# A change to a kernel

A Trainium2 kernel in raw Bass. Each change is traced through the code before it is run; then its result is given, and at the end why.

## The inputs

From the reference program:

~~~python
D_MODEL = 1024
BATCH = 1
SEQ = 1024
DEPTH = 1
DEC_BATCH = 8
DEC_SEQ = 8
PAST_LEN = 1024
PAGE_SIZE = 128
D_CONV = D_MODEL // 2
CONV_WIDTH = 3
N_HEADS = 8
HEAD_DIM = 64
D_ATT = N_HEADS * HEAD_DIM
D_FF = 4 * D_MODEL
Q_BLOCK = 128
RMS_EPS = 1e-6
SB_BIAS_INIT = -8.0
SPLIT_POINTS = (D_CONV, 2 * D_CONV, 3 * D_CONV,
                3 * D_CONV + D_ATT, 3 * D_CONV + 2 * D_ATT, 3 * D_CONV + 3 * D_ATT,
                3 * D_CONV + 3 * D_ATT + D_MODEL)
D_IN = 3 * D_CONV + 3 * D_ATT + 2 * D_MODEL
kernel_name = "hybrid_shortconv_stickbreaking_step"
_drawn_inputs = setup_inputs
def setup_inputs(seed: int = 0) -> dict:
    key = jax.random.key(seed)
    ks = jax.random.split(key, 20)
    n_pages = PAST_LEN // PAGE_SIZE
    n_used = DEC_BATCH * n_pages
    n_pool = n_used + n_used // 4
    f32 = jnp.float32
    x_prompt = jax.random.normal(ks[0], (BATCH, SEQ, D_MODEL), f32)
    x_sample = jax.random.normal(ks[1], (DEC_BATCH, DEC_SEQ, D_MODEL), f32)
    cache_k = jax.random.normal(ks[2], (DEPTH, n_pool, PAGE_SIZE, N_HEADS, HEAD_DIM), f32)
    cache_v = jax.random.normal(ks[3], (DEPTH, n_pool, PAGE_SIZE, N_HEADS, HEAD_DIM), f32)
    state_conv = jax.random.normal(ks[4], (DEPTH, DEC_BATCH, CONV_WIDTH - 1, D_CONV), f32)
    page_table = jax.random.permutation(ks[5], n_pool)[:n_used].astype(jnp.int32).reshape(DEC_BATCH, n_pages)
    norm1_w = 1.0 + 0.02 * jax.random.normal(ks[6], (DEPTH, D_MODEL), f32)
    w_in = jax.random.normal(ks[7], (DEPTH, D_MODEL, D_IN), f32) * D_MODEL ** -0.5
    conv_w = jax.random.normal(ks[8], (DEPTH, CONV_WIDTH, D_CONV), f32) * CONV_WIDTH ** -0.5
    w_proj_conv = jax.random.normal(ks[9], (DEPTH, D_CONV, D_MODEL), f32) * D_CONV ** -0.5
    w_proj_attn = jax.random.normal(ks[10], (DEPTH, D_ATT, D_MODEL), f32) * D_ATT ** -0.5
    att_bias = SB_BIAS_INIT + 0.1 * jax.random.normal(ks[16], (DEPTH, N_HEADS), f32)
    w_out = jax.random.normal(ks[11], (DEPTH, D_MODEL, D_MODEL), f32) * D_MODEL ** -0.5
    norm2_w = 1.0 + 0.02 * jax.random.normal(ks[12], (DEPTH, D_MODEL), f32)
    w_up = jax.random.normal(ks[13], (DEPTH, D_MODEL, D_FF), f32) * D_MODEL ** -0.5
    w_down = jax.random.normal(ks[14], (DEPTH, D_FF, D_MODEL), f32) * D_FF ** -0.5
    norm_f_w = 1.0 + 0.02 * jax.random.normal(ks[15], (D_MODEL,), f32)
    return {"x_prompt": x_prompt, "x_sample": x_sample, "cache_k": cache_k, "cache_v": cache_v,
            "state_conv": state_conv, "page_table": page_table, "norm1_w": norm1_w, "w_in": w_in,
            "conv_w": conv_w, "w_proj_conv": w_proj_conv, "w_proj_attn": w_proj_attn,
            "att_bias": att_bias, "w_out": w_out,
            "norm2_w": norm2_w, "w_up": w_up, "w_down": w_down, "norm_f_w": norm_f_w}
def setup_inputs(seed=0):
    import zlib
    import numpy as np
    out = dict(_drawn_inputs(seed))
    spreads = {}
    factors = {'cache_k': 5.94,
     'cache_v': 4.694,
     'w_proj_attn': 4.687,
     'att_bias': 8.0,
     'norm2_w': 3.39,
     'norm_f_w': 2.846}
    for name, (base, spread) in spreads.items():
        noise = np.random.default_rng([zlib.crc32(name.encode()), seed]).standard_normal(out[name].shape)
        drawn = base * np.exp(spread * noise) if base else spread * noise
        out[name] = __import__('jax').numpy.asarray(drawn.astype(out[name].dtype))
    for name, factor in factors.items():
        out[name] = (out[name] * factor).astype(out[name].dtype)
    return out
~~~

## The kernel

This version passes the check below. Parts that the changes do not touch are left out, as marked.

~~~python
from contextlib import ExitStack
import collections
import itertools
import concourse.bass as bass
from concourse import mybir
F32 = mybir.dt.float32
F32R = mybir.dt.float32r
I32 = mybir.dt.int32
ALU = mybir.AluOpType
ACT = mybir.ActivationFunctionType
P = 128
EPS = 1e-6
Z_MAX = 40.0
MASKED = -1e30
Q, K, V, C, U, B = range(6)
GRAN = 4
N_CONST = 2
N_COLS_IN = 6
N_IDENT, N_EARLY, N_STEPS = 2, 5, 78
CONV_STEPS = 7
def ds(start, size):
    return bass.ds(start, size)
def hybrid_layer(nc, x_prompt, x_sample, cache_k, cache_v, state_conv, page_table, norm1_w, w_in, conv_w,
                 w_proj_conv, w_proj_attn, att_bias, w_out, norm2_w, w_up, w_down, norm_f_w,
                 y_prompt, y_sample, k_prompt, v_prompt, conv_prompt, k_sample, v_sample, conv_sample):
    _, SEQ, D = x_prompt.shape
    NSEQ, NEW, _ = x_sample.shape
    _, N_POOL, PAGE, NH, HD = cache_k.shape
    N_PAGES = page_table.shape[1]
    DC = state_conv.shape[3]
    D_FF = w_up.shape[2]
    SMP = NSEQ * NEW
    NTOK = SEQ + SMP
    KT = D // P
    NB = SEQ // P
    NPAIR = NH * HD // P
    PAST = N_PAGES * PAGE
    KEYS = PAST + SMP
    NQ = D_FF // D
    NITER = NSEQ // 2
    assert PAGE == P and 2 * HD == P and DC == NPAIR * P and NB == 8 and PAST == 8 * P and 2 * NEW * NSEQ == P
    CH = [(0, 364), (364, 728), (728, NTOK)]
    COL = {Q: 3 * DC, K: 3 * DC + D // 2, V: 3 * DC + D, C: DC, U: 2 * DC, B: 0}
# ... lines 44 to 50 left out
    kv_out = {K: (k_prompt.rearrange("o b a p h d -> p (o b a) (h d)"), k_sample.rearrange("o b t h d -> (o b t) (h d)")),
# ... lines 52 to 59 left out
    with ctx:
# ... lines 61 to 78 left out
        AT_CW = NPAIR * N_OLD
        AT_W2 = AT_CW + 3 * NPAIR
        N_COL = AT_W2 + KT
        cols = place("cols", [P, N_COL - AT_CW], F32)
        w2c = cols[:, AT_W2 - AT_CW:AT_W2 - AT_CW + KT]
# ... lines 84 to 90 left out
        WIDE = KT * NTOK
# ... lines 92 to 95 left out
        HW = SEQ + 2 * SMP
        r1l = r1 + 4 * KT * HW
        assert KT * (HW + SEQ) == 2 * WIDE
        mh, ml = place("mh", [P, KT * HW], F32R, r1), place("ml", [P, KT * SEQ], F32R, r1l)
        hh, hl = place("hh", [P, KT * HW], F32R, r1), place("hl", [P, KT * SEQ], F32R, r1l)
        r3 = cursor[0]
        br = place("br", [P, WIDE], F32)
# ... lines 103 to 105 left out
        qd = [place(f"qd{h}", [P, SEQ], F32R, r3 + (2 + h) * 4 * NTOK) for h in range(2)]
# ... lines 107 to 116 left out
        xn += [place(f"xn{1 + s}", [P, D], F32, r1l + (4 + s) * 4 * SEQ) for s in range(3)]
# ... lines 118 to 138 left out
        NV = 2 + SEQ + NSEQ * (2 + NEW)
        NZ, NT = 4, 2
        kx = [place("kx0", [P, NTOK], F32R)]
        vcu = place("vcu", [P, NV], F32)
        vhl = place("vhl", [P, NB * 2 * P], F32R)
        zc = [place(f"zc{s}", [P, SEQ], F32) for s in range(NZ)]
        sp = [place(f"sp{s}", [P, SEQ], F32) for s in range(2)]
# ... lines 146 to 152 left out
        qz = [place(f"qz{h}", [P, SEQ], F32R) for h in range(2)]
# ... lines 154 to 156 left out
        TILE = 4 * NEW
# ... lines 158 to 186 left out
        def sem(name, credit=0):
            s = ctx.enter_context(nc.semaphore(name))
            if credit:
                credits.append((s, credit))
            return s
# ... lines 192 to 206 left out
        evac_hi = sem("evac_hi")
        turn_full = sem("turn_full")
        turned_used = sem("turned_used")
        th_made, tl_made = sem("th_made"), sem("tl_made")
        z_full = sem("z_full")
        zc_ready = sem("zc_ready")
        exp_done, sp_made, suffix_made, arg_made, w_made = (sem(n) for n in ("exp_done", "sp_made", "suffix_made", "arg_made", "w_made"))
        stage_made = sem("stage_made")
        stage_out = [sem(f"stage_out{s}", 1) for s in range(2)]
        vh_made, v_made = sem("vh_made"), sem("v_made")
        otmp_made, o_made = sem("otmp_made"), sem("o_made")
        qs_made, ks_made = sem("qs_made"), sem("ks_made")
        cols_in, cols_turned, cols_made = sem("cols_in"), sem("cols_turned"), sem("cols_made")
        pad_made, conv_step = sem("pad_made"), sem("conv_step")
        conv_out, conv_in, qz_zero = sem("conv_out"), sem("conv_in"), sem("qz_zero")
        ends_made, ends_turned, end_rows_made, ends_out = (sem(n) for n in ("ends_made", "ends_turned", "end_rows_made", "ends_out"))
        page_in = [sem(f"page_in{s}") for s in range(4)]
        qblk_zero, qblk_made = sem("qblk_zero"), sem("qblk_made")
        s_turned = sem("s_turned")
        kct_act, kct_dve = sem("kct_act"), sem("kct_dve")
        logits_done, sums_done = sem("logits_done"), sem("sums_done")
        new_z_read, s_zc = sem("new_z_read"), sem("s_zc")
        s_exp, s_sp, s_suffix, s_arg, s_w = (sem(n) for n in ("s_exp", "s_sp", "s_suffix", "s_arg", "s_w"))
        swt_made = sem("swt_made")
        so_full, so_copied, so_made = sem("so_full"), sem("so_copied"), sem("so_made")
        gate_done, gate_free = sem("gate_done"), sem("gate_free")
        gate_out = [sem(f"gate_out{s}") for s in range(2)]
        gate_in = [sem(f"gate_in{s}") for s in range(KT)]
# ... lines 235 to 249 left out
        UNITS = 2 * NB
        UNIT = [(h, t) for top in range(NB - 1, 0, -2) for h in range(2) for t in (top, top - 1)]
        def width(u):
            return (UNIT[u][1] + 1) * P
        def groups(u):
            n = width(u) // P
            return [(a, min(a + GRAN, n)) for a in range(0, n, GRAN)]
        def has(u):
            return 0 <= u < UNITS
        def is_pair_end(u):
            return has(u) and u % 2 == 1
        order = []
        pending, pending_from = [], [0]
        def turns_of(n):
# ... lines 264 to 272 stand in the diff
                order.append(("logits", i, n + 1))
            if n <= 1:
                if n >= 0:
                    order.append(("v_copy", i, n + 1))
                if n >= 0:
                    order.append(("suffix", i, n))
                order.append(("cap", i, n + 1))
                if n >= 0:
                    order.append(("weights", i, n))
                order.append(("softplus", i, n + 1))
            else:
                if has(n) and n > 2:
                    order.append(("softplus", i, n))
                for what in turns_of(n):
                    if what == "suffix" and has(n - 1) and n > 2:
                        order.append(("suffix", i, n - 1))
                    elif what == "low" and has(n - 3):
# ... lines 290 to 302 stand in the diff
                order.extend(("av", i, n - 3, j) for j in range(len(groups(n - 3))))
            if has(n - 2):
                order.extend(("turn", i, n - 2, j) for j in range(len(groups(n - 2))))
        FIRST, LAST = 2, UNITS + 3
        TAIL = UNITS - 4
        N_SHORT = 4
        N_LATE = 8
        AHEAD = 0.95
        def work(n):
            return 4 * P + sum(width(u) for u in (n + 1, n - 1, n - 2, n - 3) if has(u))
        def nothing():
            pass
        def head_pair(i):
            dense = iter([(k, c) for k in range(6) for c in range(3)])
            late = []
            upto = TAIL - 1
# ... lines 319 to 321 left out
            def dense_halves(n):
                seen = sum(work(m) for m in range(FIRST, n + 1))
                while n >= FIRST and len(late) < 2 * N_LATE and seen * 2 * N_LATE >= (len(late) + 1) * total * AHEAD:
# ... lines 325 to 328 left out
                    if late[-1][0] == "first_half" and chunk == (B, 0):
                        pending.extend(("conv", i, w) for w in range(3))
                        pending.extend(("b_out", i, c) for c in range(3))
                        pending_from[0] = n
            if i == 0:
# ... lines 334 to 345 left out
                half_of(Q, 0, 0)
                half_of(Q, 0, 1)
                turn_block(3)
                turn_block(4)
                half_of(K, 0, 0)
                turn_block(5)
                root(6)
                half_of(K, 0, 1)
                root(7)
                half_of(Q, 1, 0)
                turn_block(6)
                root(8)
                half_of(Q, 1, 1)
                turn_block(7)
                half_of(K, 1, 0)
                turn_block(8)
                half_of(K, 1, 1)
                for k, c in ((Q, 2), (K, 2)):
# ... lines 364 to 368 left out
            else:
# ... lines 370 to 378 left out
                for n in range(TAIL, LAST + 1):
                    unit_slot(i - 1, n, next_half if n < TAIL + N_SHORT else next_halves)
# ... lines 381 to 403 left out
        for n in range(TAIL, LAST + 1):
            unit_slot(NPAIR - 1, n, gate_half_step if n < TAIL + N_SHORT else gate_chunk)
        order.append(("p1_end",))
        order.extend(("load", "k", 0, g) for g in range(GRAN))
        N_BESIDE = 2 * (LAST + 1 - TAIL) - N_SHORT
# ... lines 409 to 443 left out
        for k, after in enumerate((0, 1, 1, 2, 2, 3, 3, 4)):
# ... lines 445 to 449 left out
        for h in range(N_BESIDE, N_GATE):
            order.append(next(gate_half))
            order.extend(beside.pop(h, ()))
# ... lines 453 to 459 left out
        HIGH = [e for e in DENSE if e[1] in (Q, K)]
        high_no = {e: n for n, e in enumerate(HIGH)}
        FIRST_BANK = {Q: (0, 0, 2), K: (1, 1, 1)}
        AFTER = {(Q, 1): (Q, 0), (K, 1): (K, 0), (K, 2): (K, 1), (V, 0): (Q, 1), (V, 1): (K, 2), (V, 2): (Q, 2)}
        def dense_bank(i, k, c):
            return FIRST_BANK[k][c] if i == 0 and k in (Q, K) else c
# ... lines 466 to 476 left out
        def chunk_read(eng, i, k, c):
            if k in (V, C):
                eng.wait_ge(dense_copied, i * 6 + 3 * (k - V) + c + 1)
            else:
                eng.wait_ge(dense_free, free_no[i, k, c] + 1 + 3)
        def bank_free(eng, i, k, c):
            if i == 0 and (k, c) in AFTER:
                chunk_read(eng, 0, *AFTER[k, c])
            elif i == 0 and k in (Q, K):
                pass
            elif k == Q:
                eng.wait_ge(dense_free, i * 12 + c + 1)
            else:
                chunk_read(eng, i, k - 1, c)
        def by_dve(t):
            return t % 2 == 1
        def kct_copied(eng, j, t):
            if by_dve(t):
                eng.wait_ge(kct_dve, j * (2 * GRAN) + (t + 1) // 2)
            else:
                eng.wait_ge(kct_act, j * (2 * GRAN) + t // 2 + 1)
        def kct_free(eng, j, t):
            group = j * GRAN + t // GRAN
            if group >= 2:
                eng.wait_ge(logits_done, group - 1)
        def key_use(j):
# ... lines 503 to 508 stand in the diff
            return i % 2 * NTOK
        def b_source(k):
            at = (k + 2) % NPAIR if k < NPAIR else k
            return slice(at * NTOK, at * NTOK + (NTOK if k < NPAIR else SEQ))
        def b_sample(tile):
            return blocks(tile, NTOK)[:, NPAIR:KT, SEQ:NTOK]
        T3 = [(0, 3 * P), (3 * P, 6 * P), (6 * P, NTOK)]
        PASSES = {-1: [((6, 7, 8), (0, 1)), ((0, 1, 2), (0, 1)), ((3, 4, 5), (0, 1))],
                  NQ - 1: [((0, 1, 2), (0, 1))]}
        for g in range(NQ - 1):
            PASSES[g] = [(tuple(range(6)), (0,)), (tuple(range(6)), (1,)), ((6, 7, 8), (0, 1))]
        LAST_BLOCKS = (3, 4, 5, 8, 6, 7)
        FINAL = (0, 1, 2) + LAST_BLOCKS
        def deep(g, p):
            return 3 - len(PASSES[g][p][1])
# ... lines 524 to 544 left out
        for g in range(NQ):
            tail += [(what, g, j, c) for j in range(2 if g == 0 else 0, KT) for c in range(3) for what in ("up", "relu")]
            for p in range(len(PASSES[g])):
                tail += [("rows", g, p, q) for q in range(KT // deep(g, p))]
# ... lines 549 to 561 left out
        for e in tail:
# ... lines 563 to 572 left out
            elif e[0] == "rows":
# ... lines 574 to 577 left out
                if q == KT // deep(g, p) - 1:
# ... lines 579 to 608 left out
        def _(sp_):
# ... lines 610 to 615 left out
            def halves(w, k0, col):
                return [w[:, k0 + 4 * s:k0 + 4 * s + 4, ds(col, P)] for s in range(2)]
# ... lines 618 to 623 left out
            def store_rows(i, tile, j):
# ... lines 625 to 628 left out
                if j < 2:
                    sp_.dma_start(prompt[:, j * GRAN:(j + 1) * GRAN, ds(i * P, P)], blocks(stage[s])).then_inc(stage_out[s], 16)
                else:
                    sp_.dma_start(sample[:, ds(i * P, P)], stage[s][0:SMP, 0:P]).then_inc(stage_out[s], 16)
            def in_tile(n):
# ... lines 634 to 639 left out
                else:
                    f = n - 6 * NPAIR - 2 * KT
                    weight_tile(n % 2, [wpc[:, 0:4, ds(f * P, P)], wpa[:, 0:4, ds(f * P, P)]], n + 1)
            def page_group(j, g, src, use):
                numbers = [sp_.value_load(pages[0:1, ds(j * (2 * N_PAGES) + g * GRAN + n, 1)]) for n in range(GRAN)]
                for n, page in enumerate(numbers):
                    sp_.dma_start(cache[g][:, n * NPAIR * P:(n + 1) * NPAIR * P].rearrange("p (o n) -> p o n", o=1),
                                  src[ds(page, 1), :, :].rearrange("o p n -> p o n")).then_inc(page_in[g], 16)
# ... lines 648 to 664 left out
            in_tile(Q)
            load_x(3)
            in_tile(K)
# ... lines 668 to 677 left out
            for e in order:
                if e[0] in ("dense", "first_half") and e[3] == 0:
                    in_tile(e[1] * 6 + e[2] + 2)
                elif e[0] == "k_out":
                    store_rows(e[1], K, e[2])
                    if e[2] == 1 and 0 < e[1] <= 2:
                        chunk_read(sp_, e[1] - 1, B, 2)
                        apart(sp_)
                        sp_.dma_start(convs[e[1] - 1], br[:, home(e[1] - 1):home(e[1] - 1) + NTOK]).then_inc(conv_out, 16)
# ... lines 687 to 694 left out
                elif e[0] == "p1_end":
                    with nc.allow_non_contiguous_dma(reason="small constants"):
                        for n in range(P // NEW):
                            sp_.dma_start(bias_s[n * NEW:(n + 1) * NEW, :],
                                          att_bias[:, n // 4 * 2 + n % 2:n // 4 * 2 + n % 2 + 1].to_broadcast([NEW, 1])).then_inc(bias_in, 16)
# ... lines 700 to 702 left out
                    for i in range(2):
                        sp_.dma_start(br[:, b_source(i)], convs[i]).then_inc(conv_in, 16)
                elif e[0] == "gates_back":
                    gates_back(e[1])
                elif e[0] == "load":
                    _, what, j, g = e
                    if what == "k":
# ... lines 710 to 725 left out
            def tail_views(tile):
# ... lines 727 to 730 left out
                if deep(g, p) == 1:
                    return [w[:, row + q, ds(512 * s, 512)] for s in range(2)]
                return [w[:, row + 2 * q + s, ds(512 * PASSES[g][p][1][0], 512)] for s in range(2)]
# ... lines 734 to 765 left out
        def _(pool):
# ... lines 767 to 789 left out
            def split_lo(s, t, behind=None):
                pool.wait_ge(w_hi, t + 1)
                if behind is not None:
                    pool.wait_ge(arg_made, behind[0] * UNITS + behind[1] + 1)
# ... lines 794 to 798 left out
            def cap_of(n):
                return ones[:, n * NEW:(n + 1) * NEW]
            for m in range(P // NEW):
                n = m // 2 % 2
                cap = cap_of(n) if m in (0, 2) else cap_of(2)
                step(g.memset(cap, 0.0))
                step(g.affine_select(out=cap, in_=cap, compare_op=ALU.is_gt, fill=1.0, base=-NEW * m,
                                     pattern=[[-1, NEW]], channel_multiplier=1))
                step(g.affine_select(out=cap, in_=cap, compare_op=ALU.is_ge, fill=1.0, base=NEW - 1 + NEW * m,
                                     pattern=[[0, NEW]], channel_multiplier=-1))
                if m not in (0, 2):
                    step(g.tensor_tensor(cap_of(n), cap_of(n), cap, ALU.mult))
            step(g.tensor_scalar(ones[:, 0:2 * NEW], ones[:, 0:2 * NEW], MASKED, Z_MAX, ALU.mult, ALU.add))
            step(g.memset(new_cap[:, :], MASKED))
            for j in range(NITER):
                for n in range(2):
                    at = j * SMP + (2 * j + n) * NEW
                    step(g.tensor_copy(new_cap[:, at:at + NEW], cap_of(n)))
            step(g.memset(ones[:, :], 1.0))
# ... lines 818 to 824 stand in the diff
            for n in range(4, 6 * NPAIR):
                split(n // 2, n % 2, (dense_done, 3 * (n - 2) + 3))
                split_lo(n % 2, n, unit_before(n))
            T0 = 3 * NPAIR
            def in_tile(n, used):
                split(n // 2, n % 2, used)
                split_lo(n % 2, n, unit_before(n) if n < 2 * T0 + 2 else None)
            G0 = 2 * T0
            for t in range(2 * KT):
                in_tile(G0 + t, (dense_done, P1_DENSE - 3 + 3 * t) if t < 2 else (gate_done, 3 * (t - 1)))
            for f in range(KT):
                in_tile(G0 + 2 * KT + f, (gate_done, 6 * KT - 3 + 3 * f) if f < 2 else (proj_done, 3 * (f - 1)))
            for n in range(len(TILES)):
# ... lines 838 to 843 left out
                high, low = by_hand(n)
# ... lines 845 to 847 left out
                g.tensor_copy(high[:, :], raw[n % 3][:, :]).then_inc(w_hi, 1)
                pool.wait_ge(w_hi, 2 * T1 + n + 1)
                apart(pool)
                g.tensor_tensor(low[:, :], raw[n % 3][:, :], f32(high[:, :]), ALU.subtract).then_inc(w_split, 1)
        @block.tensor
        def _(pe):
            mm, tr = nc.tensor.matmul, nc.tensor.transpose
            def product(out, w, lo_w, ks, mov_h, mov_l, cols, first=True, last=True):
                n = len(ks)
                for a, k in enumerate(ks):
                    x = slice(k * NTOK + cols[0], k * NTOK + cols[1])
# ... lines 859 to 875 left out
            def first_product():
                out, w = bank(dense_bank(0, Q, 0), 0, width_of(0)), CH[0]
# ... lines 878 to 911 left out
            for e in order:
# ... lines 913 to 935 left out
                elif e[0] == "gate":
# ... lines 937 to 939 left out
                    if half == 0:
                        pe.wait_ge(w_split, 6 * NPAIR + t + 1 + 2)
                        if d < 2:
                            chunk_read(pe, NPAIR - 1, B, d)
# ... lines 944 to 948 left out
                elif e[0] == "first_half":
                    _, i, k, c = e
                    if (i, k, c) == (0, Q, 0):
# ... lines 952 to 955 left out
                    if i == 0 and k == Q:
                        pe.wait_ge(xl_done, -(-CH[c][1] // P))
                    if i == 0 and (k, c) == (Q, 2):
# ... lines 959 to 964 left out
                elif e[0] == "k_out":
                    tb = turn_bank(e) * 512
                    chunk_read(pe, e[1], K, 2)
# ... lines 968 to 973 left out
                elif e[0] == "v_out":
                    tb = turn_bank(e) * 512
                    chunk_read(pe, e[1], V, 1 if e[2] == 0 else 2)
                    for b in range(GRAN * e[2], min(GRAN * e[2] + GRAN, NB + 1)):
                        n = P if b < NB else SMP
                        ins = tr(ps[0:n, tb + (b % GRAN) * P:tb + (b % GRAN) * P + P], vcu[:, b * P:b * P + n], ident[:, :])
                    ins.then_inc(turn_full, 1)
                elif e[0] == "logits":
# ... lines 982 to 985 left out
                    if u == 0:
                        chunk_read(pe, i, K, 2)
# ... lines 988 to 1114 left out
            def by_rows(g, b, h, k, w, lo_w, parts="high low"):
                t = step_no[g, b, h]
                if k == 0 and "high" in parts:
# ... lines 1118 to 1122 left out
                        pe.wait_ge(gated_a, 3 * KT - 1 + (t >= 4))
                high, low = (mh, ml) if g < 0 else (hh, hl)
                out, last = step_bank(t), k == KT - 1
                hi = high[:, k * HW + b * P:k * HW + b * P + P]
                if "high" in parts:
                    mm(out, hi, w, start=k == 0, stop=False)
                    if b < NB:
                        mm(out, low[:, k * SEQ + b * P:k * SEQ + b * P + P], w, start=False, stop=False)
                if "low" in parts:
                    return mm(out, hi, lo_w, start=False, stop=last)
            for e in tail:
# ... lines 1134 to 1140 stand in the diff
                    if g < 0:
                        if p == 0:
                            pe.wait_ge(m_lo, 3 * q + 3)
                        elif q == 0:
                            pe.wait_ge(m_lo, 3 * KT)
                    elif q == 0:
                        pe.wait_ge(h_lo, h_no[g, KT - 1, PASSES[g][p][0][-1] // 3] + 1)
# ... lines 1148 to 1160 stand in the diff
                elif e[0] == "block":
                    _, b, h = e
                    if (b, h) == (LAST_BLOCKS[0], 0):
                        pe.wait_ge(h_lo, len(h_no))
                    for k in range(KT):
                        high, low = by_hand(tile_no["rows", NQ - 1, 0, k])
                        ins = by_rows(NQ - 1, b, h, k, high[:, h * 512:h * 512 + 512], low[:, h * 512:h * 512 + 512])
                    ins.then_inc(step_done, 1)
                elif e[0] == "turn_y":
                    b = e[1]
                    n = rows_in(b)
# ... lines 1172 to 1193 left out
        def _(act):
# ... lines 1195 to 1197 left out
            def root(b):
# ... lines 1199 to 1206 left out
                A(r[0:n, 1:2], r[0:n, 0:1], ACT.Sqrt, scale=1.0 / D, bias=eps[0:n, 0:1]).then_inc(x_root, 1)
            def v_copy(i, c):
                a, z = CH[c]
                act.wait_ge(dense_done, dense_no[i, V, c] + 1)
                A(vcu[:, a:z], bank(c, 0, z - a), ACT.Copy).then_inc(dense_copied, 1)
            def evac(i, k, c):
                a, z = CH[c]
                src = bank(dense_bank(i, k, c), 0, (min(z, SEQ) if k == Q else z) - a)
                if k == Q:
                    z = min(z, SEQ)
                if k == V and c:
                    return
                if k in (Q, K):
                    act.wait_ge(dense_done, dense_no[i, k, c] + 1)
                    if k == Q and i:
                        act.wait_ge(z_full, i * UNITS)
                    for h in range(2):
                        r = slice(h * HD, h * HD + HD)
                        if k == K:
                            ins = A(kx[h][r, a:z], src[r], ACT.Copy)
                        else:
                            for to in range(2):
                                ins = A(qd[h][to * HD:to * HD + HD, a:z], src[r], ACT.Copy, scale=HD ** -0.5)
# ... lines 1230 to 1233 left out
                elif k == C:
# ... lines 1235 to 1238 left out
                    A(br[:, ds(home(i) + a, z - a)], src, ACT.Copy).then_inc(dense_copied, 1)
            def gate_evac(d):
# ... lines 1241 to 1244 left out
                A(gst[t % 2][:, a:z], bank(d % 2, 0, z - a), ACT.Copy).then_inc(gate_free, 1)
# ... lines 1246 to 1250 left out
            for e in order:
# ... lines 1252 to 1255 left out
                elif e[0] == "x_block":
# ... lines 1257 to 1259 left out
                    A(blocks(xh, NTOK)[:, :, b * P:b * P + n], blocks(ps[:, at:at + D])[:, :, 0:n], ACT.Copy).then_inc(xh_done, 1)
                elif e[0] == "x_root":
                    root(e[1])
                elif e[0] == "x_end":
                    act.wait_ge(cols_turned, 1)
                    A(ends[:, 0:AT_CW], bank(ZB, 0, AT_CW), ACT.Copy).then_inc(cols_made, 1)
                    A(cols[:, :], bank(ZB, AT_CW, N_COL), ACT.Copy).then_inc(cols_made, 1)
# ... lines 1267 to 1276 left out
                elif e[0] in ("k_out", "v_out"):
# ... lines 1278 to 1285 left out
                    tb = (TURN + turn_no[e] % 2) * 512
                    A(stage[s][0:n, 0:w], ps[0:n, tb:tb + w], ACT.Copy).then_inc(stage_made, 1)
                elif e[0] == "v_copy":
                    v_copy(e[1], e[2])
                elif e[0] == "softplus":
                    _, i, u = e
                    act.wait_ge(zc_ready, i * UNITS + u + 1)
                    A(sp[u % 2][:, 0:width(u)], zc[u % NZ][:, 0:width(u)], ACT.Exp).then_inc(exp_done, 1)
                    act.wait_ge(exp_done, i * UNITS + u + 1)
                    A(sp[u % 2][:, 0:width(u)], sp[u % 2][:, 0:width(u)], ACT.Ln, bias=1.0).then_inc(sp_made, 1)
                elif e[0] == "weights":
# ... lines 1297 to 1302 stand in the diff
                    n = both_turned((i, u), j)
                    x = UNIT[u][1] % 2 * P
                    act.wait_ge(turn_full, turn_no[e] + 1)
                    if u % 2 == 0 and n >= NT:
                        act.wait_ge(turned_used, n - NT + 1)
                    A(blocks(th[n % NT], 2 * P)[:, 0:z - a, x:x + P], blocks(bank(TURN + turn_no[e] % 2, 0, (z - a) * P)),
                      ACT.Copy).then_inc(th_made, 1)
                elif e[0] == "out":
                    _, i, u = e
                    h = UNIT[u][0]
                    act.wait_ge(turned_used, av_no[("av", i, u, len(groups(u)) - 1)] + 1)
# ... lines 1314 to 1316 left out
                    A(otmp[r, :], ps[o, AVB * 512:AVB * 512 + 2 * P], ACT.Copy).then_inc(otmp_made, 1)
                elif e[0] == "p1_end":
                    p1_over(act)
                    act.wait_ge(ends_turned, 1)
                    A(end_rows[:, :], ps[0:NPAIR * N_END, 2 * 512:2 * 512 + P], ACT.Copy).then_inc(end_rows_made, 1)
# ... lines 1322 to 1326 left out
                elif e[0] == "page":
                    _, j, t = e
                    if not by_dve(t):
                        kct_free(act, j, t)
                        act.wait_ge(s_turned, s_no[e] + 1)
                        A(blocks(kct[t // GRAN % 2][:, :], 512)[:, :, t % GRAN * P:(t % GRAN + 1) * P],
                          blocks(bank(TURN + s_no[e] % 2)), ACT.Copy).then_inc(kct_act, 1)
                elif e[0] == "b_split":
# ... lines 1335 to 1340 left out
                    A(bh[:, x], br[:, b_source(k)], ACT.Copy).then_inc(b_hi, 1)
                elif e[0] == "b_split_sample":
                    act.wait_ge(so_made, 2 * NITER)
                    A(b_sample(bh), b_sample(br), ACT.Copy).then_inc(b_hi, 1)
# ... lines 1345 to 1356 left out
                elif e[0] == "s_turn_w":
# ... lines 1358 to 1361 left out
                    A(swT[0:n, t * 512:t * 512 + w], ps[0:n, tb:tb + w], ACT.Copy).then_inc(swt_made, 1)
                elif e[0] == "s_new_sum":
                    _, j, n = e
                    act.wait_ge(so_full, j * 2 + n + 1)
                    A(so[n][:, :], ps[:, SUM[n] * 512:SUM[n] * 512 + P], ACT.Copy).then_inc(so_copied, 1)
            gate_evac(6 * KT - 1)
            for f in range(KT):
                for c in range(3):
# ... lines 1370 to 1373 left out
                    A(mh[:, f * HW + a:f * HW + z], gb[2 * f % KT][:, a:z], ACT.Copy).then_inc(m_hi, 1)
            act.preload_act_table_set("sqrt_and_others")
            squares = 0
            for e in tail:
                if e[0] == "norm":
# ... lines 1379 to 1382 left out
                    if b == NB:
                        A(x[0:SMP, :], x1[SMP:P, b * D:(b + 1) * D], ACT.Copy).then_inc(low_moved, 1)
# ... lines 1385 to 1387 left out
                    A(r[0:n, 1:2], r[0:n, 0:1], ACT.Sqrt, scale=1.0 / D, bias=eps[0:n, 0:1]).then_inc(n_root, 1)
                    act.wait_ge(n_rec, place_of[b] + 1)
                    A(x[0:n, :], own, ACT.Copy, scale=r[0:n, 2:3]).then_inc(n_scaled, 1)
                elif e[0] == "turn_y":
# ... lines 1392 to 1395 left out
                    for f in range(KT):
                        ins = A(yh[:, f * NTOK + b * P:f * NTOK + b * P + n], ps[:, at + f * P:at + f * P + n], ACT.Copy,
                                scale=w2c[:, f:f + 1])
                        if f % 4 == 3:
                            ins.then_inc(y_hi, 1)
                elif e[0] == "relu":
# ... lines 1402 to 1406 left out
                    A(hh[:, j * HW + a:j * HW + z], ts_[m % 2][:, 0:z - a], ACT.Copy).then_inc(h_hi, 1)
                elif e[0] == "wf_spread":
                    act.wait_ge(wf_in, 16)
                    act.wait_ge(y_lo, 2 * (NB + 1))
                    for h in range(2):
                        A(bank(6 + h), wfb[:, h * 512:h * 512 + 512], ACT.Copy).then_inc(wf_made, 1)
                elif e[0] == "final":
# ... lines 1414 to 1416 left out
                    if b == NB:
                        A(low_rows[0:SMP, :], x1[SMP:P, b * D:(b + 1) * D], ACT.Copy).then_inc(low_moved, 1)
# ... lines 1419 to 1424 left out
                    A(r[0:n, 1:2], r[0:n, 0:1], ACT.Sqrt, scale=1.0 / D, bias=eps[0:n, 0:1]).then_inc(f_root, 1)
                elif e[0] == "final_half":
# ... lines 1427 to 1432 left out
                    if h:
                        act.wait_ge(f_squared, squares)
                        act.wait_ge(f_half, 1)
                        A(r[:, 1:2], half_sums[:, 0:1], ACT.Sqrt, scale=1.0 / D, bias=half_sums[:, 1:2]).then_inc(f_root, 1)
        @block.vector
        def _(v):
# ... lines 1439 to 1441 left out
                V_.memset(f32(qz[h])[HD - h * HD:2 * HD - h * HD, :], 0.0).then_inc(qz_zero, 1)
            v.wait_ge(const_step, N_EARLY)
            V_.tensor_tensor(fold[:, :], ident[:, 0:HD], ident[:, HD:2 * HD], ALU.add).then_inc(fold_made, 1)
            def scale_rows(b):
                n, r = (P if b < NB else SMP), stat[b]
                v.wait_ge(x_root, b + 1)
                V_.reciprocal(r[0:n, 2:3], r[0:n, 1:2]).then_inc(x_rec, 1)
                v.wait_ge(x_rec, b + 1)
                for a, z in X_PARTS[b > 0]:
                    if b == 0:
                        v.wait_ge(w1_spread, z // 512)
# ... lines 1453 to 1459 stand in the diff
                if k in (V, C, B):
                    return
                v.wait_ge(dense_done, dense_no[i, k, c] + 1)
                at = home(i)
                if k == Q:
                    e = min(z, SEQ)
                    v.wait_ge(evac_hi, high_no[i, k, c] + 1)
                    if c == 2:
                        V_.tensor_scalar(qs[:, ds(i * SMP, SMP)], src[:, e - a:z - a], HD ** -0.5, None, ALU.mult).then_inc(qs_made, 1)
                    for h in range(2):
                        r = slice(h * HD, h * HD + HD)
                        ins = V_.scalar_tensor_tensor(out=qz[h][r, a:e], in0=src[r, 0:e - a], scalar=HD ** -0.5, in1=f32(qd[h][r, a:e]),
                                                      op0=ALU.mult, op1=ALU.subtract)
                    ins.then_inc(dense_free, 1)
                elif k == K:
                    v.wait_ge(evac_hi, high_no[i, k, c] + 1)
                    if c == 2:
                        V_.tensor_copy(ks[:, ds(i * SMP, SMP)], src[:, SEQ - a:z - a]).then_inc(ks_made, 1)
# ... lines 1478 to 1481 left out
                elif k == U:
                    if c == 0:
                        v.wait_ge(turn_full, turn_no[("v_out", i, 2)] + 1)
                        V_.memset(vcu[:, 0:2], 0.0).then_inc(pad_made, 1)
                        V_.tensor_copy(vcu[:, SB:NV].rearrange("p (b x) -> p b x", x=2 + NEW)[:, :, 0:2],
                                       ends[:, ds(i * N_OLD, N_OLD)].rearrange("p (b w) -> p b w", w=2)).then_inc(pad_made, 1)
                    e = min(z, SEQ)
                    chunk_read(v, i, C, c)
                    ins = V_.tensor_tensor(vcu[:, 2 + a:2 + e], ps[:, c * 512:c * 512 + e - a], br[:, ds(at + a, e - a)], ALU.mult)
                    if c == 2:
                        ins.then_inc(conv_step, 1)
                        x = c * 512 + e - a
                        ins = V_.tensor_tensor(vcu[:, SB:NV].rearrange("p (b x) -> p b x", x=2 + NEW)[:, :, 2:2 + NEW],
                                               ps[:, x:x + SMP].rearrange("p (b t) -> p b t", t=NEW),
                                               br[:, ds(at + SEQ, SMP)].rearrange("p (b t) -> p b t", t=NEW), ALU.mult)
                    ins.then_inc(dense_free, 1)
            def b_evac(i, c):
                a, z = CH[c]
                at = home(i)
                v.wait_ge(dense_done, dense_no[i, B, c] + 1)
                if c == 0:
                    v.wait_ge(conv_step, i * CONV_STEPS + CONV_STEPS)
# ... lines 1504 to 1525 stand in the diff
                        r = slice(h * HD, h * HD + HD)
                        own = n * 2 * NEW + h * NEW
                        dst = qblk[r, n * NPAIR * TILE:(n + 1) * NPAIR * TILE].rearrange("p (w x) -> p w x", x=TILE)[:, :, own:own + NEW]
                        src = qs[r, :].rearrange("p (w x) -> p w x", x=SMP)[:, :, ds(j * (2 * NEW) + n * NEW, NEW)]
                        V_.tensor_copy(dst, src).then_inc(qblk_made, 1)
            for e in order:
                i = e[1] if len(e) > 1 else 0
                if e[0] in ("dense", "first_half"):
                    n = dense_no[e[1:]]
                    if n > 0:
                        evac(*DENSE[n - 1])
# ... lines 1537 to 1549 left out
                elif e[0] == "conv":
                    conv(i, e[2])
                elif e[0] == "cap":
# ... lines 1553 to 1557 left out
                    bias = bias_p[:, ds(i * 2 + h, 1)]
                    if W > P:
                        V_.tensor_scalar(zc[u % NZ][:, 0:W - P], ps[:, ZB * 512:ZB * 512 + W - P], bias, Z_MAX, ALU.add, ALU.min)
                    V_.scalar_tensor_tensor(out=zc[u % NZ][:, W - P:W], in0=ps[:, ZB * 512 + W - P:ZB * 512 + W], scalar=bias,
                                            in1=diag_cap[:, :], op0=ALU.add, op1=ALU.min).then_inc(zc_ready, 1)
                elif e[0] == "suffix":
# ... lines 1564 to 1567 left out
                    V_.tensor_tensor_scan(rev, rev, rev, 0.0, ALU.add, ALU.bypass).then_inc(suffix_made, 1)
                    v.wait_ge(suffix_made, i * UNITS + u + 1)
                    V_.tensor_tensor(zc[u % NZ][:, 0:W], zc[u % NZ][:, 0:W], sp[u % 2][:, 0:W], ALU.subtract).then_inc(arg_made, 1)
                elif e[0] == "low":
# ... lines 1572 to 1579 left out
                elif e[0] == "v_split":
# ... lines 1581 to 1589 left out
                    else:
                        V_.tensor_copy(vs[:, ds(i * P, P)], stage[s][0:SMP, 0:P]).then_inc(v_made, 1)
                elif e[0] == "out":
# ... lines 1593 to 1596 left out
                    V_.tensor_tensor(br[r, ds(i * NTOK + (4 * NTOK + t // 2 * (2 * P)), 2 * P)], ps[r, AVB * 512:AVB * 512 + 2 * P],
                                     otmp[r, :], ALU.add).then_inc(o_made, 1)
                elif e[0] == "p1_end":
                    p1_over(v)
                    v.wait_ge(bias_in, 16 * (P // NEW))
# ... lines 1602 to 1613 left out
                elif e[0] == "s_cap":
# ... lines 1615 to 1617 left out
                    V_.scalar_tensor_tensor(out=zs_c[:, PAST:KEYS], in0=bank(TURN + s_no[new] % 2, 0, SMP), scalar=bias_s[:, 0:1],
                                            in1=new_cap[:, ds(j * SMP, SMP)], op0=ALU.add, op1=ALU.min).then_inc(new_z_read, 1)
                    V_.tensor_scalar(zs_c[:, 0:PAST], ps[:, ZB * 512:ZB * 512 + PAST], bias_s[:, 0:1], Z_MAX,
                                     ALU.add, ALU.min).then_inc(s_zc, 1)
                    if j + 1 < NITER:
                        own_q(j + 1)
                elif e[0] == "b_split":
                    x = b_part(e[1])
                    v.wait_ge(b_hi, e[1] + 1)
                    V_.tensor_tensor(bl[:, x], br[:, b_source(e[1])], f32(bh[:, x]), ALU.subtract).then_inc(b_lo, 1)
                elif e[0] == "b_split_sample":
                    v.wait_ge(b_hi, KT + 1)
                    V_.tensor_tensor(b_sample(bl), b_sample(br), f32(b_sample(bh)), ALU.subtract).then_inc(b_lo, 1)
                elif e[0] == "s_suffix":
# ... lines 1632 to 1634 left out
                    V_.tensor_tensor_scan(rev, rev, rev, 0.0, ALU.add, ALU.bypass).then_inc(s_suffix, 1)
                    v.wait_ge(s_suffix, j + 1)
                    V_.tensor_tensor(zs_c[:, :], zs_c[:, :], sp_s[:, :], ALU.subtract).then_inc(s_arg, 1)
                elif e[0] == "s_out":
                    _, j, n = e
                    v.wait_ge(s_turned, s_no[e] + 1)
                    for h in range(2):
                        r = slice(h * HD, h * HD + HD)
                        own = n * 2 * NEW + h * NEW
                        src = bank(TURN + s_no[e] % 2, 0, P)[r, :].rearrange("p (w x) -> p w x", x=TILE)[:, :, own:own + NEW]
                        dst = blocks(br[r, :], NTOK)[:, NPAIR:2 * NPAIR, ds(j * (2 * NEW) + (SEQ + n * NEW), NEW)]
                        ins = V_.tensor_copy(dst, src)
                    ins.then_inc(so_made, 1)
            def m_low(d):
                f, (a, z) = d // 3, CH[d % 3]
                v.wait_ge(m_hi, d + 1)
                m, e = gb[2 * f % KT], min(z, SEQ)
                ins = V_.tensor_tensor(ml[:, f * SEQ + a:f * SEQ + e], m[:, a:e], f32(mh[:, f * HW + a:f * HW + e]), ALU.subtract)
# ... lines 1653 to 1655 left out
            for d in range(3 * KT):
# ... lines 1657 to 1660 left out
                V_.tensor_tensor(gc, bank(2 + 2 * (d % 2), 0, z - a), gc, ALU.mult).then_inc(gated_c, 1)
                V_.tensor_tensor(ga, bank(3 + 2 * (d % 2), 0, z - a), ga, ALU.mult).then_inc(gated_a, 1)
# ... lines 1663 to 1666 left out
                V_.tensor_tensor(gc, gc, ga, ALU.add).then_inc(m_made, 1)
            m_low(3 * KT - 1)
            V_.memset(x1[SMP:P, NB * D:], 0.0).then_inc(low_zeroed, 1)
            def add_rows(g, b, h):
# ... lines 1671 to 1676 left out
                V_.tensor_tensor(x, step_bank(step_no[g, b, h]), x, ALU.add).then_inc(step_free, 1)
            def h_low(g, j, c):
                (a, z), m = T3[c], h_no[g, j, c]
                e = min(z, SEQ)
                v.wait_ge(h_hi, m + 1)
                ins = V_.tensor_tensor(hl[:, j * SEQ + a:j * SEQ + e], ts_[m % 2][:, 0:e - a], f32(hh[:, j * HW + a:j * HW + e]), ALU.subtract)
# ... lines 1683 to 1686 left out
            def add_low(b, low, count):
                v.wait_ge(low_moved, count)
                x = x1[0:SMP, b * D:(b + 1) * D]
                V_.tensor_tensor(x, x, low, ALU.add).then_inc(low_added, 1)
            def scale_part(b, x, part_of_w):
                r = stat[b]
                V_.scalar_tensor_tensor(out=x, in0=x, scalar=r[0:rows_in(b), 2:3], in1=part_of_w, op0=ALU.mult, op1=ALU.mult).then_inc(y_made, 1)
            late_low = []
            for e in tail:
                if e[0] not in ("up", "relu") and late_low:
                    h_low(*late_low.pop())
                if e[0] == "rows":
                    _, g, p, q = e
                    if q == KT // deep(g, p) - 1:
# ... lines 1701 to 1713 left out
                elif e[0] == "turn_y":
# ... lines 1715 to 1717 left out
                    for f in range(KT):
# ... lines 1719 to 1721 left out
                        ins = V_.scalar_tensor_tensor(out=yl[:, x], in0=ps[:, at + f * P:at + f * P + n], scalar=w2c[:, f:f + 1],
                                                      in1=f32(yh[:, x]), op0=ALU.mult, op1=ALU.subtract)
                        if f % 4 == 3:
                            ins.then_inc(y_lo, 1)
                elif e[0] == "relu":
                    _, g, j, c = e
                    (a, z), m, t = T3[c], h_no[e[1:]], step_no["up", g, j, c]
                    if j == KT - 1 and late_low:
                        h_low(*late_low.pop())
# ... lines 1731 to 1734 left out
                    if late_low:
                        h_low(*late_low.pop())
# ... lines 1737 to 1749 left out
                elif e[0] == "final_half":
                    _, b, h = e
                    r = stat[b]
                    if h == 0:
                        v.wait_ge(f_squared, len(FINAL))
                        V_.tensor_scalar(half_sums[:, 1:2], r[:, 0:1], 1.0 / D, EPS, ALU.mult, ALU.add).then_inc(f_half, 1)
# ... lines 1756 to 1784 left out
~~~

## The check

Each version is built for the chip and then run in the instruction-level simulator with its race detector on. The run must end, and the outputs must be finite and agree with the reference within bounds. A version can fail by a data race, a semaphore race, a deadlock, NaN or inf, wrong values, a read of memory that it has not written, or a refusal by the build. The simulator fills memory that was never written with NaN and refuses most reads of bytes that still belong to an earlier tile. The race detector takes semaphore waits and drains, with what follows from them, as order. Queue order serves between TensorE's matmuls and transposes, except in the row-tile case below; on another engine it does not order a compute instruction's write after an earlier compute instruction's read, whatever the distance. It also counts as data races, when nothing orders them, two engines on one PSUM bank and 32-partition quadrant, reads included; two matmuls from different row tiles of one tiling mode into one bank and quadrant; and two Pool instructions in which different Q7 cores both read or both write the same 16 partitions, the cores being counted from each operand's start partition. A wait on an engine's compute instruction covers its earlier compute instructions. Most reads of SBUF or PSUM bytes last written under another tensor's name are refused, padding included.

## Change 1, to the kernel above

~~~diff
--- before.py
+++ after.py
@@ -264,9 +264,11 @@
             if n == TAIL - 2:
                 return "low", "suffix", "cap"
             if n == TAIL - 1:
+                return "cap", "low", "out", "suffix"
+            if n < TAIL:
+                return "suffix", "low", "cap"
+            if n == TAIL + 1:
                 return "cap", "suffix", "low"
-            if n < TAIL or n == TAIL + 1:
-                return "suffix", "low", "cap"
             return "low", "cap", "suffix"
         def unit_slot(i, n, fill):
             if has(n + 1):
@@ -290,13 +292,17 @@
                         order.extend(("low", i, n - 3, j) for j in range(len(groups(n - 3))))
                     elif what == "cap" and has(n + 1):
                         order.append(("cap", i, n + 1))
+                    elif what == "out":
+                        order.append(("out", i, n - 4))
                 if has(n - 1) and n > 2:
                     order.append(("weights", i, n - 1))
             if n in (1, 2, 3):
                 order.append(("v_split", i, n - 1))
             if pending and n > pending_from[0]:
                 order.append(pending.pop(0))
-            if is_pair_end(n - 4):
+                if order[-1][0] == "conv" and order[-1][2] == 0:
+                    order.append(pending.pop(0))
+            if is_pair_end(n - 4) and "out" not in turns_of(n):
                 order.append(("out", i, n - 4))
             fill()
             if is_pair_end(n - 3):
@@ -503,6 +509,11 @@
             return 0 if j == 0 else 2 * j - 1
         def value_use(j):
             return 2 * NITER - 1 if j == NITER - 1 else 2 * j + 2
+        SB = 2 + SEQ
+        def taps(i, w):
+            outs = (br[:, ds(home(i), SEQ)], br[:, ds(home(i) + SEQ, SMP)].rearrange("p (b t) -> p b t", t=NEW))
+            ins_ = (vcu[:, w:w + SEQ], vcu[:, SB:NV].rearrange("p (b x) -> p b x", x=2 + NEW)[:, :, w:w + NEW])
+            return outs, ins_, cols[:, ds(i + w * NPAIR, 1)]
         def b_part(k):
             return slice(k * NTOK, k * NTOK + (NTOK if k < NPAIR else SEQ))
         def home(i):
@@ -818,7 +829,7 @@
             for s in range(2):
                 split(1, s, (dense_done, dense_no[0, s, 2] + 1))
                 split_lo(s, 2 + s)
-            behind = {Q: (-1, 7), K: (-1, 15), U: (0, 2), B: (0, 4)}
+            behind = {Q: (-1, 7), K: (-1, 13), U: (0, 2), B: (0, 4)}
             def unit_before(n):
                 i, k = divmod(n, 6)
                 return (i + behind[k][0], behind[k][1]) if k in behind else None
@@ -1134,7 +1145,8 @@
                 if e[0] == "rows":
                     _, g, p, q = e
                     n = tile_no[e]
-                    if deep(g, p) == 1:
+                    by_parts = deep(g, p) == 1 and q < KT - 1
+                    if by_parts:
                         pe.wait_ge(w_hi, 2 * T1 + n + 1)
                     else:
                         pe.wait_ge(w_split, base + n + 1)
@@ -1148,13 +1160,13 @@
                     high, low = by_hand(n)
                     for kk in range(deep(g, p)):
                         k = q * deep(g, p) + kk
-                        for parts in (("high", "low") if deep(g, p) == 1 else ("high low",)):
+                        for parts in (("high", "low") if by_parts else ("high low",)):
                             if parts == "low":
                                 pe.wait_ge(w_split, base + n + 1)
                             for b, h in itertools.product(*PASSES[g][p]):
                                 at = (h if deep(g, p) == 1 else kk) * 512
                                 ins = by_rows(g, b, h, k, high[:, at:at + 512], low[:, at:at + 512], parts)
-                                if k == KT - 1 and "low" in parts:
+                                if k == KT - 1:
                                     ins.then_inc(step_done, 1)
                     if k < KT - 1:
                         ins.then_inc(step_done, 1)
@@ -1297,6 +1309,12 @@
                     _, i, u = e
                     act.wait_ge(arg_made, i * UNITS + u + 1)
                     A(zc[u % NZ][:, 0:width(u)], zc[u % NZ][:, 0:width(u)], ACT.Exp).then_inc(w_made, 1)
+                elif e[0] == "conv" and e[2] == 0:
+                    i = e[1]
+                    chunk_read(act, i, U, 2)
+                    act.wait_ge(conv_step, i * CONV_STEPS + 1)
+                    for out, x in zip(*taps(i, 0)[:2]):
+                        A(out, x, ACT.Copy, scale=taps(i, 0)[2]).then_inc(conv_step, 1)
                 elif e[0] == "turn":
                     _, i, u, j = e
                     a, z = groups(u)[j]
@@ -1453,7 +1471,6 @@
                     x = xr[0:n, b * D + a:b * D + z]
                     V_.scalar_tensor_tensor(out=x, in0=x, scalar=r[0:n, 2:3], in1=ps[0:n, W1_BANK * 512 + a:W1_BANK * 512 + z],
                                             op0=ALU.mult, op1=ALU.mult).then_inc(x_scaled, 1)
-            SB = 2 + SEQ
             def evac(i, k, c):
                 a, z = CH[c]
                 src = bank(dense_bank(i, k, c), 0, z - a)
@@ -1504,22 +1521,16 @@
                 V_.tensor_tensor(br[:, ds(at + a, z - a)], bank(c, 0, z - a), br[:, ds(at + a, z - a)], ALU.mult).then_inc(dense_free, 1)
             def conv(i, w):
                 if w == 0:
-                    chunk_read(v, i, U, 2)
-                    v.wait_ge(pad_made, i * 2 + 2)
-                    v.wait_ge(conv_step, i * CONV_STEPS + 1)
+                    return
+                if w == 2:
                     V_.tensor_copy(ends[:, ds(i * 2 + AT_CW, 2)], vcu[:, SEQ:SEQ + 2]).then_inc(ends_made, 1)
                     V_.tensor_copy(ends[:, ds(i * N_OLD, N_OLD)].rearrange("p (b w) -> p b w", w=2),
                                    vcu[:, SB:NV].rearrange("p (b x) -> p b x", x=2 + NEW)[:, :, NEW:NEW + 2]).then_inc(ends_made, 1)
-                wc = cols[:, ds(i + w * NPAIR, 1)]
-                outs = (br[:, ds(home(i), SEQ)], br[:, ds(home(i) + SEQ, SMP)].rearrange("p (b t) -> p b t", t=NEW))
-                ins_ = (vcu[:, w:w + SEQ], vcu[:, SB:NV].rearrange("p (b x) -> p b x", x=2 + NEW)[:, :, w:w + NEW])
+                outs, ins_, wc = taps(i, w)
                 for q in range(2):
-                    if w == 0:
-                        op = V_.tensor_scalar(outs[q], ins_[q], wc, None, ALU.mult)
-                    else:
-                        v.wait_ge(conv_step, i * CONV_STEPS + 1 + 2 * (w - 1) + q + 1)
-                        op = V_.scalar_tensor_tensor(out=outs[q], in0=ins_[q], scalar=wc, in1=outs[q], op0=ALU.mult, op1=ALU.add)
-                    op.then_inc(conv_step, 1)
+                    v.wait_ge(conv_step, i * CONV_STEPS + 1 + 2 * (w - 1) + q + 1)
+                    V_.scalar_tensor_tensor(out=outs[q], in0=ins_[q], scalar=wc, in1=outs[q], op0=ALU.mult,
+                                            op1=ALU.add).then_inc(conv_step, 1)
             def own_q(j):
                 for n in range(2):
                     for h in range(2):
~~~

### Trace

1. Hunks in the diff's order.
 - `turns_of`: slot TAIL-1 becomes "cap, low, out, suffix", and slot TAIL+1 becomes "cap, suffix, low".
 - `unit_slot`: "out" may be emitted inside the loop; a popped conv with w = 0 pulls a second pending item; the later "out" is skipped where the loop gave it.
 - `SB` and a new `taps(i, w)` stand at kernel level: views of `br`, `vcu`, `cols`.
 - `behind[K]`: unit 15 becomes 13 (Pool's wait on `arg_made`).
 - PE "rows": `by_parts` excludes q = KT-1; `step_done` condition altered.
 - ACT gains a "conv" branch for w = 0: it writes `br` from `vcu` and increments `conv_step` twice.
 - Vector drops w = 0, moves the `ends` copies to w = 2, and runs taps 1 and 2.

2. `turns_of` with "out". UNITS = 16, TAIL = 12, so slot 11 emits `("out", i, n - 4)`, which is unit 7, a pair end. Its av entries are emitted in slot 10 by `("av", i, n - 3, j)`, so the PE work precedes it. The old site is guarded by `"out" not in turns_of(n)`, so unit 7's out occurs once. Slot 13 only changes the order of cap 14, suffix 12 and low 10. For cap 14, "logits" for n+1 stands at the slot's start. Suffix 12 needs softplus 12, emitted in slot 11 or before the loop at n = 12. No cycle shows in the printed lines.

3. Pending. The list is conv 0, conv 1, conv 2, b_out 0 to 2. The first pop gives conv 0; since `order[-1][2] == 0`, conv 1 is appended immediately after it. Conv 2 follows a slot later. The list still holds five items after the first pop, so the second pop has something to take.

4. `taps`. `home` is defined a few lines below, but it is called only when the block bodies run. `NV`, `vcu`, `cols` and `br` exist. The scale `cols[:, ds(i + w * NPAIR, 1)]` is the `wc` expression of the old code. ScalarE takes a [P,1] scale operand and SBUF input and output, as the skill page "ScalarE: Activation LUTs" states. The two views have matching shapes: 1024 elements, and 8 by 8 elements.

5. Operand readiness on ACT. `chunk_read(act, i, U, 2)` waits on `dense_free`, incremented by Vector after its last U product. Vector's memset and `ends` copy into `vcu` come earlier on that engine, so the dropped `pad_made` wait is covered: a wait on an engine's compute instruction covers its earlier compute instructions. `conv_step >= i * 7 + 1` covers the prompt product. The C values in `br` were read by those same Vector products before ACT overwrites them. `cols` is written by ACT itself at "x_end", with `cols_made`; where that is waited on is left out.

6. Count of `conv_step`. Per pair: Vector's U product gives 1, ACT gives 2, Vector taps 1 and 2 give 4, a total of 7 = CONV_STEPS. The `b_evac` wait on `i * CONV_STEPS + CONV_STEPS` still names the full sum. The totals agree, but the increments now come from two engines, so their order must be checked.

7. First trip, i = 0, base value 1 after the U product. ACT issues output 0 (prompt, value to 2) and output 1 (samples, value to 3). Vector reaches conv 0, returns, and at once runs conv 1:
 - q = 0: `v.wait_ge(conv_step, 0 + 1 + 0 + 0 + 1)` = 2. This is met by ACT's output 0.
 - Vector then runs the prompt tap, which reads and writes `outs[0]`, and its `.then_inc(conv_step, 1)` adds one.
 - q = 1: the wait is for 1 + 0 + 1 + 1 = 3, intended to mean ACT's output 1.
 Can another increment make the 3? Vector's own q = 0 increment needs only the value 2. If ACT's output 1 is still in flight, the value goes 2 to 3 by Vector's tap. The wait then passes while ACT has not written `outs[1]`.

8. Does something else order them? Between conv 0 and conv 1 Vector executes nothing, because conv 0 is `return`. Conv 1 holds no wait other than those on `conv_step`; no `drain`, no second semaphore. ACT's output 1 follows output 0 on ACT without any wait on Vector. So ACT's second increment and Vector's first are unordered, and the wait for 3 can be met by either. In the old code all seven increments were Vector's own, and the count named one instruction. The prompt tap covers 1024 elements and the sample copy 64, so ACT will ordinarily finish first, but time is not order.

9. Middle and last trips. For i = 1 the values are 9 and 10, for i = 3 they are 23 and 24; the ambiguity is the same. At w = 2 the waits are 4 and 5 for i = 0. A value of 4 can only be reached by the U product, with both ACT and Vector's first tap, or by the U product, ACT's first and both Vector taps; the latter needs the ambiguous passage of step 7. The consequent data hazard, `outs[1]` read before ACT wrote it, is the same fault seen at the bytes.

10. `ends` copies at w = 2 have no wait of their own, but Vector has already passed `conv_step >= 2` in conv 1, which rests on the U evacuations. They read `vcu`, which is not rewritten by then: ACT's next `v_copy` waits on `dense_done` for a later pair, after PE waits behind B's `dense_free`, itself behind seven `conv_step`. That closes.

11. `behind[K]` at 13: Pool waits for `arg_made` of an earlier unit, a weaker and earlier condition on the same monotone Vector count. `w_hi` still guards the split's input. It serves timing only.

12. PE rows, deep 1: q = 0 to 6 issue highs after `w_hi`, lows after `w_split`. At q = 7 `by_parts` is false, so PE waits `w_split` first, and each (b, h) gets high and low in one call, ending `stop=last`, then `step_done`. For deep 2, `parts` is always "high low", so `k == KT - 1` gives the old condition. With deep 1 the last k has only one parts pass, so one increment per bank results. The count holds.

13. Weighing. The schedule, buffers, counts and PE change close. The shared counter `conv_step` does not: ACT's second increment and Vector's tap-1 increment race to satisfy Vector's wait for base+3. That ambiguity exists on every schedule as a matter of ordering, independent of times, in the first pair. The data race on the sample columns of `br` follows from it and is ranked below. The forecast is a semaphore race.

Verdict before the run: it fails with a semaphore race (chance of passing: 6 in 100).

### Result

The version failed with a semaphore race.

~~~text
SemaphoreRace: DVE (I-16551) waits for semaphore $155 conv_step >= 3, which can be met by Activation (I-14553) (incremented it to 3) and also by DVE (I-16549) (incremented it to 4): on hardware the wait may pass after either.
~~~

## Trying a fix

Step 7 found this: the wait for `conv_step >= 3` is tap 1's `q = 1` wait in the first pair. Activation's 3 is the sample output; DVE's 4 is tap 1's prompt product. With that wait at 3, that product must not start before both ACT increments.

~~~diff
--- before.py
+++ after.py
@@ -1529,5 +1529,5 @@
                 outs, ins_, wc = taps(i, w)
                 for q in range(2):
-                    v.wait_ge(conv_step, i * CONV_STEPS + 1 + 2 * (w - 1) + q + 1)
+                    v.wait_ge(conv_step, i * CONV_STEPS + 1 + max(2, 2 * (w - 1) + q + 1))
                     V_.scalar_tensor_tensor(out=outs[q], in0=ins_[q], scalar=wc, in1=outs[q], op0=ALU.mult,
                                             op1=ALU.add).then_inc(conv_step, 1)
~~~

Tap 1 now waits for base+3 at both outputs, so Vector's first increment comes after both of ACT's. Tap 2 still waits for base+4 and base+5, made by Vector in order, and the total stays seven. No wait names a later entry. The remaining risk is a second fault in left-out lines, chiefly whether ACT's read of `cols` is ordered after its own write; Vector's old read suggests that an existing wait covers it. Chance of passing: 85 in 100.

The patched version passed the check.

The run bears out the cause and the patch; it was not made on a chip. "must not start before both ACT increments" holds only while both engines count on `conv_step` and tap 1's `q = 1` wait is for base+3: the prompt tap needs only the prompt copy. The patch closes the fault but orders more than needed, giving up overlap of that tap with ACT's sample copy. A semaphore for ACT's two copies would keep it. The forecast's word on `cols` guesses at left-out lines.

## Why change 1 failed

The rule comes from the check: a wait for a count must not be met by an uncounted increment that is ordered neither after the wait nor after the increments it counted. In the kernel before the change all of `conv_step`'s increments were Vector's own, so each count named one instruction.

With the ambiguous wait a chip could read `outs[1]` before ACT writes it: the engines are synchronised only by semaphores (Trainium skill, the architecture page). This was not run on a chip.

The trace in hindsight. Step 7 decided it, and step 8 rightly finds nothing else ordering the two increments. Step 9's 9 and 10, 23 and 24, 4 and 5 recount too.

Step 2 is imprecise: "emitted in slot 11 or before the loop at n = 12" leaves open two places, of which the second is right. `order.append(("softplus", i, n))` puts softplus 12 in slot 12; its conclusion holds.

Steps 10 and 11 rest partly on left-out lines (`free_no`, the split). The patched version keeps the schedule, `behind` and PE changes, so the check found no fault in them. The data race on the sample columns, named in step 13, is closed there too, since tap 1 starts after both of ACT's copies.

To carry over. When one step of a counted chain moves to another engine, check whether a wait on the shared count can be met by an increment that it does not count, the waiting engine's own earlier increments included, and that is ordered neither after the wait nor after the increments it counts. If so, give the moved step its own semaphore, for example, or order that increment by waiting for all of the moved step's increments before the waiting engine's first instruction after that step that adds to the count.
